# A change to a kernel

A Trainium2 kernel in Tile for eight cores. Each change is traced through the code before it is run; then its result is given, and at the end why.

## The inputs

From the reference program:

~~~python
D_MODEL = 1024
BATCH = 1
SEQ = 512
DEPTH = 2
GRID_W = 64
CTX_LEN = 256
EPS = 1e-6
N_REC = (DEPTH + 1) // 2
N_ATT = DEPTH // 2
A_HEADS = 4
A_KEY = 128
A_VAL = D_MODEL // (2 * A_HEADS)
A_QK = A_HEADS * A_KEY
A_V = A_HEADS * A_VAL
B_HEADS = 4
B_VAL = D_MODEL // (2 * B_HEADS)
B_KEY = B_VAL // 2
B_QK = B_HEADS * B_KEY
B_V = B_HEADS * B_VAL
B_GATE_RANK = 16
GLA_GATE_NORM = 16.0
LA_CHUNK = 32
REC_WIDTHS = (A_QK, A_QK, A_QK, A_V, A_V, B_QK, B_QK, B_V, B_GATE_RANK, B_GATE_RANK, B_V)
REC_IN = sum(REC_WIDTHS)
REC_OUT = A_V + B_V
C_HEAD_DIM = 64
C_HEADS = D_MODEL // C_HEAD_DIM
C_KV_HEADS = 4
C_Q = C_HEADS * C_HEAD_DIM
C_KV = C_KV_HEADS * C_HEAD_DIM
WINDOW = 128
ATT_BLOCK = 128
ROPE_BASE = 10000.0
FFN_HIDDEN = -(-(8 * D_MODEL) // (3 * 256)) * 256
kernel_name = 'hybrid_hgrn2_gla_swa_dit_block'
_drawn_inputs = setup_float32
def setup_float32(seed: int = 0) -> dict:
    key = jax.random.key(0)
    ks = jax.random.split(key, 19)
    def nrm(k, shape, fan_in, gain=1.0):
        return jax.random.normal(k, shape, jnp.float32) * (gain * fan_in ** -0.5)
    return {
        'x': jax.random.normal(ks[0], (BATCH, SEQ, D_MODEL), jnp.float32),
        'c': jax.random.normal(ks[1], (BATCH, D_MODEL), jnp.float32),
        'ctx': jax.random.normal(ks[2], (BATCH, CTX_LEN, D_MODEL), jnp.float32),
        'c_ctx': jax.random.normal(ks[3], (D_MODEL,), jnp.float32),
        'ada_w': nrm(ks[4], (DEPTH, D_MODEL, 6 * D_MODEL), D_MODEL, 0.5),
        'ada_b': 0.02 * jax.random.normal(ks[5], (DEPTH, 6 * D_MODEL), jnp.float32),
        'norm_g': 1.0 + 0.05 * jax.random.normal(ks[6], (DEPTH, 4, D_MODEL), jnp.float32),
        'rec_w_in': nrm(ks[7], (N_REC, D_MODEL, REC_IN), D_MODEL),
        'rec_w_out': nrm(ks[8], (N_REC, REC_OUT, D_MODEL), REC_OUT),
        'rec_lb_logits': 0.5 * jax.random.normal(ks[9], (N_REC + 1, 2, A_QK), jnp.float32),
        'rec_w_g2': nrm(ks[10], (N_REC, 2, B_GATE_RANK, B_QK), B_GATE_RANK),
        'rec_b_g2': 0.1 * jax.random.normal(ks[11], (N_REC, 2, B_QK), jnp.float32),
        'rec_gn_a': 1.0 + 0.05 * jax.random.normal(ks[12], (N_REC, A_VAL), jnp.float32),
        'rec_gn_b': 1.0 + 0.05 * jax.random.normal(ks[13], (N_REC, B_VAL), jnp.float32),
        'att_w_qkv': nrm(ks[14], (N_ATT, D_MODEL, C_Q + 2 * C_KV), D_MODEL),
        'att_w_o': nrm(ks[15], (N_ATT, C_Q, D_MODEL), C_Q),
        'att_sink': 0.5 * jax.random.normal(ks[16], (N_ATT, C_HEADS), jnp.float32),
        'ffn_w_in': nrm(ks[17], (DEPTH, D_MODEL, 2 * FFN_HIDDEN), D_MODEL),
        'ffn_w_out': nrm(ks[18], (DEPTH, FFN_HIDDEN, D_MODEL), FFN_HIDDEN),
    }
def setup_float32(seed=0):
    import zlib
    import numpy as np
    out = dict(_drawn_inputs(seed))
    spreads = {}
    factors = {'rec_lb_logits': 6.447,
     'rec_b_g2': 5.602,
     'rec_gn_a': 5.418,
     'rec_gn_b': 5.057,
     'att_sink': 8.0}
    for name, (base, spread) in spreads.items():
        noise = np.random.default_rng([zlib.crc32(name.encode()), seed]).standard_normal(out[name].shape)
        drawn = base * np.exp(spread * noise) if base else spread * noise
        out[name] = __import__('jax').numpy.asarray(drawn.astype(out[name].dtype))
    for name, factor in factors.items():
        out[name] = (out[name] * factor).astype(out[name].dtype)
    return out
def setup_inputs():
    return {k: jnp.asarray(v).astype(jnp.bfloat16) for k, v in setup_float32(0).items()}
~~~

## The kernel

This version passes the check below. Parts that the changes do not touch are left out, as marked.

~~~python
import numpy as np
import ml_dtypes
import concourse.bass as bass
from concourse import mybir
BF = mybir.dt.bfloat16
F32 = mybir.dt.float32
U16 = mybir.dt.uint16
A = mybir.AluOpType
AF = mybir.ActivationFunctionType
AX = mybir.AxisListType
G8 = [list(range(8))]
DBG = None
EPS = 1e-6
ALL = ("core_a", "core_b", "hbm")
PAIR = ("core_a", "core_b")
def input_shard_spec():
    return {
        "rec_lb_logits": (None, "hbm", PAIR),
        "rec_w_g2": (None, "hbm", None, PAIR),
        "rec_b_g2": (None, "hbm", PAIR),
        "ffn_w_out": (None, ALL, None),
    }
def bf(a):
    return np.ascontiguousarray(a).astype(ml_dtypes.bfloat16)
def make_consts():
# ... lines 26 to 38 left out
    c["cmask"] = np.ascontiguousarray(np.tile(m, (1, 6)))
# ... lines 40 to 76 left out
def kernel(tc, ins, outs):
# ... lines 78 to 84 left out
    def dbg(name, ap, dt=F32):
        if DBG is None or not isinstance(DBG, dict):
            return
        t = nc.dram_tensor("dbg_" + name, list(ap.shape), dt)
        nc.gpsimd.dma_start(out=t[:], in_=ap)
        DBG[name] = "dbg_" + name
    with tc.sbuf_pool(name="w", bufs=1) as wp, \
# ... lines 92 to 97 left out
        def lnexp():
            nc.scalar.preload_act_table_set("natural_log_exp_and_others")
        def b2():
            return p2.tile([128, 2, 512], F32, name="b2")
        def b1():
            return pp1.tile([128, 512], F32, name="b1")
        def keep(rhs, n):
            ps = b1()
            for _ in range(n):
                nc.tensor.matmul(ps[:, 0:rhs.shape[-1]], lhsT=ident, rhs=rhs, start=True, stop=True)
        def hold(dst, src):
            nc.gpsimd.tensor_copy(dst, src)
        def nodep(i, group):
            tc.declare_no_dep(i.ins, group=group, reason="the slots written are distinct")
        def b2h():
            return p2.tile([128, 2, 1024], BF, name="b2h", tag="b2")
        def b1h():
            return pp1.tile([128, 1024], BF, name="b1h", tag="b1")
        ld = nc.sync.dma_start
        lnexp()
        smc = sp.tile([16, 128], BF, name="smc")
        ld(out=smc[0:8, :], in_=ins["c"][0, :].rearrange("(a b) -> a b", a=8))
        ld(out=smc[8:16, :], in_=ins["c_ctx"][:].rearrange("(a b) -> a b", a=8))
        cs = wp.tile([128, 320], BF, name="cs")
        ld(out=cs[:], in_=cst["cst"][:, :])
# ... lines 123 to 126 left out
        W = ins["rec_w_in"]
        wlr = mp.tile([128, 8, 16], BF, name="wlr")
        ld(out=wlr[:], in_=W[0, :, ds(d * 16 + 3584, 16)].rearrange("(k p) c -> p k c", p=128))
        wg2 = mp.tile([16, 128], BF, name="wg2")
        gld(out=wg2[:, 0:64], in_=ins["rec_w_g2"][0, 0, :, :])
        gld(out=wg2[:, 64:128], in_=ins["rec_w_g2"][0, 0, :, :])
        ada = ins["ada_w"]
        adab = ins["ada_b"]
        aw0 = mp.tile([128, 8, 256], BF, name="aw0", tag="aw")
        ld(out=aw0[:], in_=ada[0, :, ds(pid * 256, 256)].rearrange("(k p) c -> p k c", p=128))
        ab0 = sp.tile([1, 256], BF, name="ab0")
        gld(out=ab0[:], in_=adab[0:1, ds(pid * 256, 256)])
        pb = wp.tile([128, 4], F32, name="pb")
        gld(out=pb[:], in_=cst["pb"][:, :])
        eps = pb[:, 3:4]
        sm = sp.tile([96, 128], BF, name="sm")
        nc.vector.memset(sm[:], 0.0)
        nc.scalar.dma_start(out=sm[0:64, :], in_=ins["norm_g"].rearrange("l n (a b) -> (l n a) b", b=128))
        perm = mp.tile([128, 128], BF, name="perm")
        ld(out=perm[:], in_=cst["perm"][ds(d, 1), :, :].rearrange("a p f -> (a p) f"))
        nc.scalar.dma_start(out=sm[80:82, :], in_=ins["rec_lb_logits"][:, 0, :])
        nc.scalar.dma_start(out=sm[82:83, :], in_=ins["rec_gn_a"][0:1, :])
        nc.scalar.dma_start(out=sm[83:84, :], in_=ins["rec_gn_b"][0:1, :])
        nc.scalar.dma_start(out=sm[84:85, 0:64], in_=ins["rec_b_g2"][0, :, :])
        nc.scalar.dma_start(out=sm[84:85, 64:128], in_=ins["rec_b_g2"][0, :, :])
        xu = wp.tile([128, 2, 6144], BF, name="xu", tag="wqkv")
        x_sb = xu[:, 0, :].rearrange("p (t c) -> p t c", t=6)
        uT = xu[:, 1, :].rearrange("p (k t) -> p k t", k=8)
        for t in range(2):
            ld(out=x_sb[:, t, :], in_=ins["ctx"][0, ds(d * (128 * (1 - 2 * t)) + t * 128, 128), :])
        for t in range(4):
            ld(out=x_sb[:, 2 + t, :], in_=ins["x"][0, ds(d * (128 * (3 - 2 * t)) + t * 128, 128), :])
        def wcol(name, off, n):
            t = mp.tile([128, 8, n], BF, name=name)
            ld(out=t[:], in_=W[0, :, ds(off, n)].rearrange("(k p) c -> p k c", p=128))
            return t
        def wsl(off, n):
            return W[0, :, ds(off, n)].rearrange("(k p) c -> p k c", p=128)
        xo = sp.tile([96, 1024], BF, name="xo")
        ld(out=xo[0:64, :], in_=ins["x"][0, ds(pid * 64, 64), :])
        ld(out=xo[64:96, :], in_=ins["ctx"][0, ds(pid * 32, 32), :])
        wz = wcol("wz", d * 512 + hh * 128 + 512, 128)
        wqk = mp.tile([128, 8, 128], BF, name="wqk")
        ld(out=wqk[:, :, 0:64], in_=wsl(hh * 64 + 2560, 64))
        ld(out=wqk[:, :, 64:128], in_=wsl(hh * 64 + 2816, 64))
        wq = wcol("wq", hh * 128, 128)
        wv = mp.tile([128, 8, 256], BF, name="wv")
        ld(out=wv[:, :, 0:128], in_=wsl(hh * 128 + 1536, 128))
        ld(out=wv[:, :, 128:256], in_=wsl(hh * 128 + 3072, 128))
        cmask = mp.tile([128, 768], U16, name="cmask")
        ld(out=cmask[:], in_=cst["cmask"][:, :])
        rst = mp.tile([128, 768], BF, name="rst")
        ld(out=rst[:], in_=cst["rst"][:, :])
        ab1 = sp.tile([1, 512], BF, name="ab1")
        ld(out=ab1[:], in_=adab[0:1, ds(pid * 512 + 2048, 512)])
        ab2 = wp.tile([1, 768], BF, name="ab2")
        ld(out=ab2[:], in_=adab[1:2, ds(pid * 768, 768)])
        aw1 = mp.tile([128, 8, 512], BF, name="aw1", tag="aw")
        ld(out=aw1[:], in_=ada[0, :, ds(pid * 512 + 2048, 512)].rearrange("(k p) c -> p k c", p=128))
        aw2 = wp.tile([128, 8, 768], BF, name="aw2", tag="wi")
        ld(out=aw2[:], in_=ada[1, :, ds(pid * 768, 768)].rearrange("(k p) c -> p k c", p=128))
        wg = wp.tile([128, 8, 1024], BF, name="wg", tag="wg")
        ld(out=wg[:, :, 0:512], in_=W[0, :, 2048:2560].rearrange("(k p) c -> p k c", p=128))
        ld(out=wg[:, :, 512:1024], in_=W[0, :, 3616:4128].rearrange("(k p) c -> p k c", p=128))
        rope = wp.tile([128, 2, 64], F32, name="rope")
        ld(out=rope[:], in_=cst["rope"][ds(pid, 1), :, :, :].rearrange("a p c t -> (a p) c t"))
        amask = wp.tile([128, 642], BF, name="amask")
        ld(out=amask[:], in_=cst["amask"][ds(pid, 1), :, :].rearrange("a p c -> (a p) c"))
        snk = wp.tile([128, 8], BF, name="snk")
        sk = ins["att_sink"][0, :].rearrange("(r e) -> e r", e=2)
        for e in range(2):
            ld(out=snk[e * 64:(e + 1) * 64, :], in_=sk[e:e + 1, :].to_broadcast([64, 8]))
        wout = wp.tile([128, 8, 1024], BF, name="wout", tag="wout")
        ld(out=wout[:], in_=ins["rec_w_out"][0].rearrange("(k p) c -> p k c", p=128))
        def ffn_load(l):
            wi = wp.tile([128, 8, 704], BF, name="wi%d" % l, tag="wi")
            fi = ins["ffn_w_in"]
            ld(out=wi[:, :, 0:352], in_=fi[l, :, ds(pid * 352, 352)].rearrange("(k p) c -> p k c", p=128))
            ld(out=wi[:, :, 352:704], in_=fi[l, :, ds(pid * 352 + 2816, 352)].rearrange("(k p) c -> p k c", p=128))
            return wi
        def ffn_load_out(l, mark=None):
            wo = wp.tile([128, 3, 1024], BF, name="wo%d" % l, tag="wo")
            if mark is not None:
                hold(wo[:, 0:3:2, 0:1], mark.unsqueeze(1).to_broadcast([128, 2, 1]))
            ld(out=wo[:, 0:2, :], in_=ins["ffn_w_out"][l, 0:256, :].rearrange("(k p) c -> p k c", p=128))
            ld(out=wo[0:96, 2, :], in_=ins["ffn_w_out"][l, 256:352, :])
            return wo
        ones = wp.tile([128, 128], BF, name="ones")
# ... lines 215 to 218 left out
        wlrT = mp.tile([16, 1024], BF, name="wlrT", tag="v")
        nc.vector.tensor_copy(wlrT[:], lrp[0:16, :])
        lgp = b2()
        for k in range(8):
            nc.tensor.matmul(lgp[:, k // 4, (k % 4) * 128:(k % 4 + 1) * 128], lhsT=wlrT[:, k * 128:(k + 1) * 128], rhs=wg2[:], start=True, stop=True)
        wgl = mp.tile([128, 8, 128], BF, name="wgl", tag="EB")
        nc.vector.tensor_copy(wgl[:].rearrange("p (a k) c -> p a (k c)", a=2), lgp[:])
        smp = b1h()
        nc.tensor.transpose(smp[:, 0:16], smc[:], ident[0:16, 0:16])
        e0 = sp.tile([128, 16], F32, name="e0")
        nc.scalar.activation(e0[:], smp[:, 0:16], AF.Exp, scale=-1.0)
        nc.vector.tensor_scalar(e0[:], e0[:], 1.0, None, A.add)
        nc.vector.reciprocal(e0[:], e0[:])
        s16 = wp.tile([128, 2, 8], BF, name="s16")
        nc.vector.tensor_tensor(s16[:].rearrange("p a b -> p (a b)"), smp[:, 0:16], e0[:], A.mult)
        def mods_mm(ps, parts):
            i = 0
            for (aw, ab, n, name) in parts:
                for c in range(n):
                    for k in range(8):
                        nc.tensor.matmul(ps[:, 2 * i:2 * i + 2], lhsT=aw[:, k, c * 128:(c + 1) * 128], rhs=s16[:, :, k],
                                         start=(k == 0), stop=False)
                    nc.tensor.matmul(ps[:, 2 * i:2 * i + 2], lhsT=ab[0:1, c * 128:(c + 1) * 128], rhs=ones[0:1, 0:2],
                                     start=False, stop=True)
                    i += 1
            return ps
        def mods_send(ps, parts):
            o = 0
            mo = wp.tile([128, 2 * sum(p[2] for p in parts)], F32, name="mo" + parts[0][3])
            views, sent = [], []
            for (aw, ab, n, name) in parts:
                al = wp.tile([128, 8, 2 * n], F32, name="ma" + name)
                sent.append((al, o, n))
                views.append(al[:].rearrange("p r (i v) -> p (r i) v", v=2))
                o += n
            nc.vector.tensor_copy(mo[:], ps[:, 0:2 * o])
            alls = [al[:] for (al, _, _) in sent]
            with tc.collective(replica_groups=G8, shared_outs=alls, sems=1) as cc:
                (sem,) = cc.sems
                inc = 0
                for (al, o, n) in sent:
                    inc = inc + cc.remote_dma_broadcast_einops(al[:], mo[:, 2 * o:2 * (o + n)], remote_sem=sem, repeat="R p f -> S p R f")
                cc.wait_inc(sem, inc, acquire=alls)
            return views
        def ng(l, n):
            return smt[:, (l * 4 + n) * 8:(l * 4 + n) * 8 + 8]
        def bc(ap, n):
            return ap.unsqueeze(2).to_broadcast([ap.shape[0], ap.shape[1], n])
        def gscale(sc, g, name, add1):
            t = wp.tile([128, 8, 2], F32, name=name)
            nc.vector.scalar_tensor_tensor(t[:], sc, 1.0 if add1 else 0.0, bc(g, 2), A.add, A.mult)
            return t
        def expand(src, name, n, pool=None, tag=None):
            t = (pool or wp).tile([128, 8, n], BF, name=name, tag="ex" + (tag or name))
            nc.gpsimd.tensor_copy(t[:, :, 0:64], src[:, :, 0:1].to_broadcast([128, 8, 64]))
            if n > 64:
                nc.gpsimd.tensor_copy(t[:, :, 64:96], src[:, :, 1:2].to_broadcast([128, 8, 32]))
            return t
        smp2 = b1h()
        nc.tensor.transpose(smp2[:, 0:96], sm[:], ident[0:96, 0:96])
        smt = wp.tile([128, 96], F32, name="smt")
        nc.scalar.copy(smt[:], smp2[:, 0:96])
        (m0a,) = mods_send(mods_mm(b1(), [(aw0, ab0, 2, "0a")]), [(aw0, ab0, 2, "0a")])
        B0 = m0a[:, 0:8, :]
        A0 = gscale(m0a[:, 8:16, :], ng(0, 0), "A0", True)
        lbt = sp.tile([128, 4], F32, name="lbt")
        nc.vector.tensor_tensor(lbt[:, 3:4], smt[:, 81:82], smt[:, 80:81], A.subtract)
        nc.scalar.activation(lbt[:, 0:1], lbt[:, 3:4], AF.Exp)
        nc.vector.tensor_scalar(lbt[:, 0:1], lbt[:, 0:1], 1.0, None, A.add)
        nc.vector.reciprocal(lbt[:, 0:1], lbt[:, 0:1])
        nc.vector.tensor_scalar(lbt[:, 1:2], lbt[:, 0:1], -1.0, 1.0, A.mult, A.add)
        nc.vector.tensor_scalar(lbt[:, 2:3], lbt[:, 0:1], 1.0, -1.0, A.mult, A.add)
        lb, oml, lbm1 = lbt[:, 0:1], lbt[:, 1:2], lbt[:, 2:3]
        nbg = wp.tile([128, 1], F32, name="nbg")
        nc.vector.tensor_scalar(nbg[:], smt[:, 84:85], -1.0, None, A.mult)
        keep(aw0[:, 0, :], 14)
        ss = sp.tile([128, 8], F32, name="ss")
        rs = sp.tile([128, 8], F32, name="rs")
        tl = [b2h(), b2h(), b2h(), b1h(), b1h()]
        up = [tl[k // 2][:, k % 2, :] if k < 6 else tl[k - 3] for k in range(8)]
        for g in range(3):
            t = 2 * g
            jk = sp.tile([128, 1024], BF, name="jk", tag="STA")
            nc.scalar.activation(jk[:], x_sb[:, t, :], AF.Square, accum_out=ss[:, t:t + 1])
            jk2 = sp.tile([128, 1024], BF, name="jk2", tag="STB")
# ... lines 304 to 306 left out
            for e in range(2):
                nc.vector.tensor_scalar(x_sb[:, t + e, :], x_sb[:, t + e, :], rs[:, t + e:t + e + 1], None, A.mult)
            for e in range(2):
                for k in range(8):
                    nc.tensor.transpose(up[k][:, (t + e) * 128:(t + e + 1) * 128], x_sb[:, t + e, k * 128:(k + 1) * 128], perm[:])
            for _ in range((12, 6, 8)[g]):
                nc.tensor.transpose(tl[4][:, 768:896], x_sb[:, t + 1, 0:128], perm[:])
        for k in (0, 1, 2, 3, 4, 5, 6, 7):
            ps = up[k]
            if k in (0, 2, 5):
                nc.scalar.activation(uT[:, k, 0:256], ps[:, 0:256], AF.Identity, bias=B0[:, k, 1:2], scale=A0[:, k, 1:2])
                nc.scalar.activation(uT[:, k, 256:768], ps[:, 256:768], AF.Identity, bias=B0[:, k, 0:1], scale=A0[:, k, 0:1])
            else:
                nc.vector.tensor_scalar(uT[:, k, 0:256], ps[:, 0:256], A0[:, k, 1:2], B0[:, k, 1:2], A.mult, A.add)
                nc.vector.tensor_scalar(uT[:, k, 256:768], ps[:, 256:768], A0[:, k, 0:1], B0[:, k, 0:1], A.mult, A.add)
        dbg("uT", uT, BF)
        def t2(name, dt=F32, n=384, tag=None):
            return sp.tile([128, 2, n], dt, name=name, tag=tag or name)
        def fl(t):
            return t[:].rearrange("p a b -> p (a b)")
        man = tc.manual_schedule(engines={mybir.EngineType.DVE})
        man.__enter__()
        pman = tc.manual_schedule(engines={mybir.EngineType.PE})
        pman.__enter__()
        gman = tc.manual_schedule(engines={mybir.EngineType.Pool})
        gman.__enter__()
        def pmm(ps, w, g, m=128, ks=range(8)):
            for k in ks:
                nc.tensor.matmul(ps[0:m, g, 0:384], lhsT=w[:, k, :], rhs=uT[:, k, g * 384:(g + 1) * 384],
                                 start=(k == 0), stop=(k == 7))
        def vproj(g):
            ps = b1()
            for e in range(2):
                t = 2 * g + e
                for k in range(8):
                    nc.tensor.matmul(ps[:, e * 256:(e + 1) * 256], lhsT=uT[:, k, t * 128:(t + 1) * 128], rhs=wv[:, k, :],
                                     start=(k == 0), stop=(k == 7))
            return ps
        def vevac(g, ps):
            h = slice(2 * g, 2 * g + 2)
            nc.scalar.copy(v[:, h, :].rearrange("p a b -> p (a b)"), ps[:])
            nc.gpsimd.tensor_copy(vm[0:64, h, 0, :], v[0:64, h])
            nc.gpsimd.tensor_copy(vm[64:128, h, 1, :], v[64:128, h])
        def scan(src, name):
            b = sp.tile([128, 12, 64], F32, name="b" + name, tag="ta")
            nc.vector.tensor_tensor_scan(b[:].rearrange("p a b -> p (a b)"), rst[:], fl(src), 0.0, A.mult, A.add)
            c = sp.tile([128, 12, 64], F32, name="c" + name)
            nc.vector.tensor_tensor(c[:], b[:], b[:, :, 31:32].to_broadcast([128, 12, 64]), A.subtract)
            dd = sp.tile([128, 12], F32, name="d" + name)
            nc.vector.tensor_tensor(dd[:, 0:11], c[:, 0:11, 63], b[:, 1:12, 31], A.add)
            return c, dd
        so = sp.tile([96, 4], F32, name="so")
        jo = sp.tile([96, 1024], BF, name="jo", tag="sq")
# ... lines 360 to 363 left out
        for (ps, w) in ((zp, wz), (xp, wgl)):
# ... lines 365 to 382 left out
        vm = mp.tile([128, 6, 2, 256], BF, name="vm")
        nc.gpsimd.memset(vm[:], 0.0)
        Rall = sp.tile([128, 2, 12, 128], BF, name="Rall")
        for a in range(2):
            nc.gpsimd.memset(Rall[:, a, 0, :], 0.0)
        ST = {}
# ... lines 389 to 394 left out
        v = mp.tile([128, 6, 256], BF, name="v", tag="v")
# ... lines 396 to 402 left out
        EB = t2("EB", BF)
        DA = sp.tile([128, 12], F32, name="DA")
        DB = sp.tile([128, 12], F32, name="DB")
# ... lines 406 to 410 left out
        kB = sp.tile([64, 2, 384], BF, name="kB")
        kTA = sp.tile([128, 6, 128], BF, name="kTA", tag="kTA")
        kTB = sp.tile([128, 6, 64], BF, name="kTB")
# ... lines 414 to 421 left out
        xon = sp.tile([96, 1024], BF, name="xon", tag="sq")
# ... lines 423 to 429 left out
        R = {"A": Rall[:, 0], "B": Rall[:, 1]}
        Q = {}
        U = {}
        def updates(base, nm, kd, kT, vo):
            ps = b2() if base == 0 else pp1.tile([128, 1, 512], F32, name="b1u", tag="b1")
            for t in range(base, min(base + 4, 6)):
                o = t - base
                nc.tensor.matmul(ps[0:kd, o // 2, (o % 2) * 256:(o % 2 + 1) * 256].rearrange("p (a b) -> p a b", b=128),
                                 lhsT=kT[:, t, :], rhs=vm[:, t, :, vo:vo + 128], start=True, stop=True)
            U[nm, base] = ps
        def chain(n, which="AB"):
            base = 0 if n < 8 else 4
            o = n - base * 2
            for (nm, kd, kT, D, vo) in heads:
                if nm not in which:
                    continue
                u = U[nm, base][0:kd, o // 4, (o % 4) * 128:(o % 4 + 1) * 128]
                q = sp.tile([128, 128], F32, name="Q" + nm, bufs=3)
                if n == 0:
                    nc.vector.tensor_copy(q[0:kd], u)
                else:
                    nc.vector.scalar_tensor_tensor(q[0:kd], Q[nm][0:kd], D[0:kd, n - 1:n], u, A.mult, A.add)
                Q[nm] = q
                if nm == "A" or n % 2 == 0:
                    nc.scalar.activation(R[nm][0:kd, n + 1, :], q[0:kd], AF.Copy, scale=D[0:kd, n:n + 1])
                else:
                    nc.gpsimd.tensor_scalar(R[nm][0:kd, n + 1, :], q[0:kd], D[0:kd, n:n + 1], None, A.mult)
        def score_mm(kd, kk, qq):
            ps = b2()
            for t in range(6):
                g, o = t // 3, (t % 3) * 128
                nc.tensor.matmul(ps[:, g, o:o + 128], lhsT=kk[0:kd, g, o:o + 128], rhs=qq[0:kd, g, o:o + 128], start=True, stop=True)
            return ps
        def score_mask(nm, ps):
            nc.vector.copy_predicated(ST[nm][:], cmask[:].rearrange("p (a b) -> p a b", a=2), ps[:, :, 0:384])
# ... lines 465 to 474 left out
        uo = sp.tile([128, 8, 96], BF, name="uo")
        ut = sp.tile([128, 8, 96], BF, name="ut", tag="qs")
        nc.scalar.copy(ut[:].rearrange("p a b -> p (a b)"), pso[:, 0:768])
        for (lo, hi, vv) in ((0, 64, 0), (64, 96, 1)):
            n = hi - lo
            nc.gpsimd.tensor_tensor(uo[:, :, lo:hi], ut[:, :, lo:hi], A0[:, :, vv:vv + 1].to_broadcast([128, 8, n]), A.mult)
            nc.gpsimd.tensor_tensor(uo[:, :, lo:hi], uo[:, :, lo:hi], B0[:, :, vv:vv + 1].to_broadcast([128, 8, n]), A.add)
        qp = b2()
        pmm(qp, wq, 0)
# ... lines 484 to 502 left out
        for g in range(2):
            nc.tensor.matmul(pk[0:64, g, 0:384], lhsT=sel, rhs=qkB[:, g, :], start=True, stop=True)
        sA = score_mm(128, ki, qd)
        chain(1, "B")
        vevac(2, v2)
        chain(2, "B")
        nc.scalar.copy(kB[:], pk[0:64, :, 0:384])
        p0b = [(aw1, ab1, 4, "0b")]
        mps = mods_mm(b1(), p0b)
        for n in range(3, 6):
            chain(n, "B")
        (m0b,) = mods_send(mps, p0b)
        score_mask("A", sA)
        chain(6, "B")
        chain(7, "B")
        updates(4, "A", 128, kTA, 0)
        updates(4, "B", 64, kTB, 128)
        sB = score_mm(64, kB, qkB)
# ... lines 521 to 524 left out
        st = sp.tile([128, 8, 192], BF, name="st")
        oo = [b2(), b2()]
        for _ in range(7):
            nc.tensor.matmul(oo[0][:, 0, 0:384], lhsT=ident, rhs=wv[:, 0:2, :].rearrange("p a b -> p (a b)")[:, 0:384], start=True, stop=True)
        qs_ = {"A": qd, "B": qkB}
        def odst(t, a):
            if t < 2:
                return oo[t][:, 1, a * 128:(a + 1) * 128]
            return oo[(t - 2) // 2][:, 0, a * 256 + (t % 2) * 128:a * 256 + (t % 2 + 1) * 128]
        for t in range(6):
            for a, (nm, kd, kT, D, vo) in enumerate(heads):
                g, o = t // 3, (t % 3) * 128
                nc.tensor.matmul(odst(t, a), lhsT=v[:, t, vo:vo + 128], rhs=ST[nm][:, g, o:o + 128], start=True, stop=False)
                for e in range(2):
                    nc.tensor.matmul(odst(t, a)[:, e * 64:(e + 1) * 64], lhsT=R[nm][0:kd, 2 * t + e, :],
# ... lines 540 to 543 left out
                cp(st[:, 4 * i:4 * i + 4, lo:lo + 2 * n].rearrange("p b (a t) -> p b a t", a=2), src.rearrange("p (a b t) -> p b a t", a=2, t=n))
        rvs_ = [sp.tile([128, 8, 192], BF, name="rv%d" % i) for i in range(2)]
        with tc.collective(replica_groups=G8, shared_outs=[rvs_[0][:], rvs_[1][:]], sems=1) as cc:
            inc = cc.remote_dma_broadcast_einops(rvs_[0][:], st[:], remote_sem=cc.sems[0], rearrange="R p S f -> S p R f")
            inc = inc + cc.remote_dma_broadcast_einops(rvs_[1][:], st[:, ::-1, :], remote_sem=cc.sems[0], rearrange="R p S f -> S p R f")
            cc.wait_inc(cc.sems[0], inc, acquire=[rvs_[0][:], rvs_[1][:]])
        gp = b2()
        for f in range(8):
            for k in range(8):
                nc.tensor.matmul(gp[:, f // 4, (f % 4) * 96:(f % 4 + 1) * 96], lhsT=wg[:, k, f * 128:(f + 1) * 128], rhs=uo[:, k, :],
                                 start=(k == 0), stop=(k == 7))
        gs = t2("gs", tag="ta")
        nc.scalar.activation(gs[:], gp[:, :, 0:384], AF.Sigmoid)
        lnexp()
        X = wp.tile([128, 8, 96], F32, name="X")
        xt = b1h()
        for k in range(8):
            nc.tensor.transpose(xt[:, k * 96:(k + 1) * 96], xo[:, k * 128:(k + 1) * 128], ident[0:96, 0:96])
        nc.scalar.copy(X[:].rearrange("p a b -> p (a b)"), xt[:, 0:768])
        p1 = [(aw2, ab2, 6, "1")]
        mps = mods_mm(b1(), p1)
        keep(wg[:, 0, 0:512], 2)
        gman.__exit__(None, None, None)
        wqkv = wp.tile([128, 8, 1536], BF, name="wqkv", tag="wqkv")
        ld(out=wqkv[:], in_=ins["att_w_qkv"][0].rearrange("(k p) c -> p k c", p=128))
        wi0 = ffn_load(0)
        wo0 = ffn_load_out(0)
        yo = sp.tile([128, 8, 96], F32, name="yo", tag="tf")
        ysq = sp.tile([128, 2, 384], BF, name="ysq", tag="EB")
        rr = t2("rr", tag="tg")
        yg = t2("yg", tag="te")
        yT = sp.tile([128, 8, 96], BF, name="yT", tag="qs")
        yof = yo[:].rearrange("p (a f) t -> p a (f t)", a=2)
        gn = b2()
        gt = t2("gt", tag="sg")
        for a in range(2):
            for (o, n, lo) in ((0, 32, 64), (64, 64, 0)):
                r5 = [rvs_[e][:, :, o:o + 2 * n].rearrange("p (h e) (a t) -> p a h e t", e=2, t=n)[:, a, :, e, :] for e in range(2)]
                nc.vector.tensor_tensor(yo[:, a * 4:(a + 1) * 4, lo:lo + n], r5[0], r5[1][:, :, ::-1], A.add)
            nc.vector.tensor_tensor(ysq[:, a, :], yof[:, a, :], yof[:, a, :], A.mult)
            nc.tensor.matmul(gn[:, a, 0:384], lhsT=ones[:], rhs=ysq[:, a, :], start=True, stop=True)
        for a in range(2):
            nc.vector.scalar_tensor_tensor(gt[:, a, :], gp[:, a, 0:384], smt[:, 82 + a:83 + a], gs[:, a, :], A.mult, A.mult)
            nc.vector.tensor_tensor(yg[:, a, :], yof[:, a, :], gt[:, a, :], A.mult)
            nc.scalar.activation(rr[:, a, :], gn[:, a, 0:384], AF.Ln, scale=1.0 / 128, bias=eps)
            nc.scalar.activation(rr[:, a, :], rr[:, a, :], AF.Exp, scale=-0.5)
        keep(wout[:, 0, 0:512], 6)
        for a in range(2):
            nc.vector.tensor_tensor(yT[:, 4 * a:4 * a + 4, :].rearrange("p f t -> p (f t)"), yg[:, a, :], rr[:, a, :], A.mult)
        M1 = gscale(m0b[:, 0:8, :], ng(0, 1), "M1", False)
        A2 = gscale(m0b[:, 16:24, :], ng(0, 2), "A2", True)
        M2 = gscale(m0b[:, 24:32, :], ng(0, 3), "M2", False)
        M1x, A2x, B2x, M2x = expand(M1, "M1x", 96), expand(A2, "A2x", 96), expand(m0b[:, 8:16, :], "B2x", 96), expand(M2, "M2x", 96)
        y2 = [b2(), b2()]
        for dt in range(8):
            for f in range(8):
                nc.tensor.matmul(y2[dt // 4][:, 0, (dt % 4) * 96:(dt % 4 + 1) * 96], lhsT=wout[:, f, dt * 128:(dt + 1) * 128], rhs=yT[:, f, :],
                                 start=(f == 0), stop=(f == 7))
        def rstd(src, n, name):
            ps = b1()
            for k in range(8):
                nc.tensor.matmul(ps[:, 0:n], lhsT=ones[:], rhs=src[:, k * n:(k + 1) * n], start=(k == 0), stop=(k == 7))
            r0 = sp.tile([128, n], F32, name="rsl" + name)
            r = sp.tile([128, n], BF, name="rst" + name)
            nc.scalar.activation(r0[:], ps[:, 0:n], AF.Ln, scale=1.0 / 1024, bias=eps)
            nc.scalar.activation(r[:], r0[:], AF.Exp, scale=-0.5)
            return r[:].unsqueeze(1).to_broadcast([128, 8, n])
        def resid(ps, n, Mx, Xin, name, dt=F32):
            s = sp.tile([128, 8, n], BF, name="rsq")
            w = sp.tile([128, 8, n], BF, name="rw")
            w2 = sp.tile([128, 8, n], BF, name="rw2")
            Xn = wp.tile([128, 8, n], dt, name="X" + name)
            fh = lambda t, i: t[:, 4 * i:4 * i + 4, :].rearrange("p f t -> p (f t)")
            for i in range(2):
                nc.scalar.activation(fh(s, i), ps[i][:, 0, 0:4 * n], AF.Square)
            for i in range(2):
                nc.vector.tensor_tensor(fh(w, i), ps[i][:, 0, 0:4 * n], fh(Mx, i), A.mult)
            r = rstd(s[:].rearrange("p a b -> p (a b)"), n, name + "a")
            if dt == F32:
                keep(w[:, 4:8, :].rearrange("p a b -> p (a b)"), 7)
            for i in range(2):
                h = slice(4 * i, 4 * i + 4)
                nc.vector.tensor_tensor(w2[:, h], w[:, h], r[:, h], A.mult)
            for i in range(2):
                h = slice(4 * i, 4 * i + 4)
                nc.vector.tensor_tensor(Xn[:, h], Xin[:, h], w2[:, h], A.add)
            return Xn
        def norm(Xn, n, Ax, Bx, name):
            s = sp.tile([128, 8, n], BF, name="nsq")
            w = sp.tile([128, 8, n], BF, name="nw")
            w2 = sp.tile([128, 8, n], BF, name="nw2")
            hs = sp.tile([128, 8, n], BF, name="h" + name)
            for i in range(2):
                h = slice(4 * i, 4 * i + 4)
                nc.scalar.activation(s[:, h], Xn[:, h], AF.Square)
                nc.vector.tensor_tensor(w[:, h], Xn[:, h], Ax[:, h], A.mult)
            r = rstd(s[:].rearrange("p a b -> p (a b)"), n, name + "b")
            keep(w[:, 4:8, :].rearrange("p a b -> p (a b)"), 6)
            for i in range(2):
                h = slice(4 * i, 4 * i + 4)
                nc.vector.tensor_tensor(w2[:, h], w[:, h], r[:, h], A.mult)
            for i in range(2):
                h = slice(4 * i, 4 * i + 4)
                nc.vector.tensor_tensor(hs[:, h], w2[:, h], Bx[:, h], A.add)
            return hs
        def ffn(h, n, wi, wo, name, after=None):
            ha = [sp.tile([128, 8, 4, n], BF, name="ha%s%d" % (name, i), tag="ha%d" % i) for i in range(2)]
# ... lines 651 to 659 left out
            N = rg * n
            nc.scalar.preload_act_table(AF.Silu)
            keep(h[:, 0:4, :].rearrange("p a b -> p (a b)"), 10 if n == 96 else 8)
            act = sp.tile([128, 3, 8 * n], BF, name="act" + name, tag="act")
            for m in range(3):
                mw = 128 if m < 2 else 96
                gps = [b2() for _ in range(2)]
                for gr in ([[0, 1]] if m == 0 and ng_ == 2 else [[g] for g in range(ng_)]):
                    for kh in range(2):
                        for (ps, off) in ((gps[0], 0), (gps[1], 352)):
                            for g in gr:
                                for k in range(4 * kh, 4 * kh + 4):
                                    nc.tensor.matmul(ps[0:mw, g, 0:N].rearrange("p (r t) -> p r t", t=n), lhsT=wi[:, k, off + m * 128:off + m * 128 + mw],
                                                     rhs=ha[kh][:, g * rg:(g + 1) * rg, k - 4 * kh, :], start=(k == 0), stop=(k == 7))
                for g in range(ng_):
                    sl = sp.tile([128, N], BF, name="sl" + name, tag="sl", bufs=3)
                    nc.scalar.activation(sl[0:mw], gps[0][0:mw, g, 0:N], AF.Silu)
                    nc.vector.tensor_tensor(act[0:mw, m, g * N:(g + 1) * N], gps[1][0:mw, g, 0:N], sl[0:mw], A.mult)
                if m == 0 and after is not None:
                    after(act[:, 0, 0:1])
            lnexp()
            pieces = ((0, 4), (4, 6), (6, 8))
            Ps, rvs = [], []
            for (lo, hi) in pieces:
                Ps.append(sp.tile([128, 8, hi - lo, n], BF, name="P%s%d" % (name, lo), tag="P%d" % lo))
                rvs.append(sp.tile([128, 8, (hi - lo) * n], BF, name="rv%s%d" % (name, lo), tag="rv%d" % lo))
            alls = [rv[:] for rv in rvs]
            with tc.collective(replica_groups=G8, shared_outs=alls, sems=3) as cc:
                incs = []
                for c, (lo, hi) in enumerate(pieces):
                    P = Ps[c]
# ... lines 691 to 708 left out
            for c, (lo, hi) in enumerate(pieces):
                o = (lo % 4) * n
                if c == 1:
                    keep(act[:, 0, 0:384], 4)
                for r in range(8):
                    nc.tensor.matmul(yps[lo // 4][:, 0, o:o + (hi - lo) * n], lhsT=ident, rhs=rvs[c][:, r, :], start=(r == 0), stop=(r == 7))
            return yps
        X1 = resid(y2, 96, M1x, X[:], "1")
        mix.__exit__(None, None, None)
        late = tc.sbuf_pool(name="late", bufs=1, reuse_waits="tile")
        fp = late.__enter__()
        sp = fp
        dbg("X1", X1[:])
        rq = fp.tile([128, 4, 2, 128], BF, name="rq")
        nc.gpsimd.memset(rq[:], 0.0)
        am0 = fp.tile([128, 8, 321], BF, name="am0")
        nc.gpsimd.tensor_copy(am0[:, :, 0:320], amask[:, 0:320].unsqueeze(1).to_broadcast([128, 8, 320]))
        nc.gpsimd.tensor_copy(am0[:, :, 320:321], snk[:].unsqueeze(2))
        h0 = norm(X1, 96, A2x, B2x, "0")
        wao = wp.tile([128, 8, 1024], BF, name="wao", tag="wout")
        def load_wao(mark):
            hold(wao[:, 0:8:4, 0:1], mark.unsqueeze(1).to_broadcast([128, 2, 1]))
            ao = ins["att_w_o"][0].rearrange("(p two j e) c -> p two e j c", p=2, two=2, j=4)
            for p in range(2):
                for e in range(2):
                    ld(out=wao[e * 64:(e + 1) * 64, p * 4:(p + 1) * 4, :], in_=ao[p, e])
        (m1,) = mods_send(mps, p1)
        A3 = gscale(m1[:, 8:16, :], ng(1, 0), "A3", True)
        M3 = gscale(m1[:, 16:24, :], ng(1, 1), "M3", False)
        A4 = gscale(m1[:, 32:40, :], ng(1, 2), "A4", True)
        M4 = gscale(m1[:, 40:48, :], ng(1, 3), "M4", False)
        A3x, B3x = expand(A3, "A3x", 96), expand(m1[:, 0:8, :], "B3x", 96)
        M3x, A4x, B4x = expand(M3, "M3x", 64, wp, "M1x"), expand(A4, "A4x", 64, wp, "A2x"), expand(m1[:, 24:32, :], "B4x", 64, wp, "B2x")
        f0 = ffn(h0, 96, wi0, wo0, "f0", load_wao)
        wqp = wp.tile([128, 8, 1024], BF, name="wqp", tag="wg")
        for p in range(2):
            for e in range(2):
                nc.vector.tensor_copy(wqp[:, :, p * 512:(p + 1) * 512].rearrange("p k (j two e) -> p k j two e", two=2, e=64)[:, :, :, e, :],
                                      wqkv[:, :, (2 * p + e) * 256:(2 * p + e + 1) * 256].rearrange("p k (j e) -> p k j e", e=64))
        wi1 = ffn_load(1)
        X2 = resid(f0, 96, M2x, X1[:], "2")
        M4x = expand(M4, "M4x", 64, wp, "M2x")
        wo1 = ffn_load_out(1, X2[:, 4, 0:1])
        h1 = norm(X2, 96, A3x, B3x, "1")
        kvp = b1()
        for f in range(4):
            for k in range(8):
                nc.tensor.matmul(kvp[:, f * 96:(f + 1) * 96], lhsT=wqkv[:, k, 1024 + f * 128:1024 + (f + 1) * 128], rhs=h1[:, k, :],
                                 start=(k == 0), stop=(k == 7))
        qp = b2()
        def qproj(f):
            for k in range(8):
                nc.tensor.matmul(qp[:, 0, f * 64:(f + 1) * 64], lhsT=wqp[:, k, f * 128:(f + 1) * 128], rhs=h1[:, k, 0:64], start=(k == 0), stop=(k == 7))
        qproj(0)
        qproj(1)
        qb = sp.tile([128, 8, 64], BF, name="qb")
        kvl = sp.tile([128, 4, 64], BF, name="kvl")
        kvc = sp.tile([128, 4, 32], BF, name="kvc")
        kb = sp.tile([128, 2, 64], BF, name="kb")
        kvp = kvp[:, 0:384].rearrange("p (f t) -> p f t", t=96)
        cosb = lambda n: rope[:, 0:1, :].to_broadcast([128, n, 64])
        sinb = lambda n: rope[:, 1:2, :].to_broadcast([128, n, 64])
        k1 = sp.tile([128, 2, 64], F32, name="k1")
        k2 = sp.tile([128, 2, 64], F32, name="k2")
        nc.vector.tensor_copy(kb[:], kvp[:, 0:2, 0:64])
        nc.vector.tensor_copy(kvl[:, 2:4, :], kvp[:, 2:4, 0:64])
        nc.scalar.copy(kvc[:], kvp[:, :, 64:96])
        swk = b1()
        nc.tensor.matmul(swk[:, 0:128], lhsT=rot, rhs=kb[:].rearrange("p a b -> p (a b)"), start=True, stop=True)
        for f in range(2, 8):
            qproj(f)
# ... lines 780 to 783 left out
        sw = b2()
        nc.tensor.matmul(sw[:, 0, :], lhsT=rot, rhs=qb[:].rearrange("p a b -> p (a b)"), start=True, stop=True)
        keep(qb[:].rearrange("p a b -> p (a b)"), 4)
        KL = fp.tile([128, 4, 8, 64], BF, name="KL")
        KC = fp.tile([128, 4, 8, 32], BF, name="KC")
# ... lines 789 to 793 left out
        q1 = sp.tile([128, 8, 64], F32, name="q1")
        q2 = sp.tile([128, 8, 64], F32, name="q2")
# ... lines 796 to 802 left out
        def kwin(f, lo, n):
            return KL[:, f].rearrange("p r t -> p (r t)")[:, ds(half * 128 + lo, n)]
        Vr = fp.tile([128, 2, 5, 128], BF, name="Vr")
        Vl = fp.tile([128, 2, 5, 128], BF, name="Vl")
# ... lines 807 to 809 left out
        nm = sp.tile([128, 8], F32, name="nm")
        dn = sp.tile([128, 8], F32, name="dn")
        rd = sp.tile([128, 8], F32, name="rd")
        oT = sp.tile([128, 2, 256], BF, name="oT")
        Kl = fp.tile([128, 2, 640], BF, name="Kl")
        nc.scalar.copy(Kl[:, :, 0:384], KL[:, 0:2].rearrange("p f r t -> p f (r t)")[:, :, ds(half * 128, 384)])
        nc.vector.tensor_copy(Kl[:, :, 384:640], KC[:, 0:2].rearrange("p f r t -> p f (r t)"))
        def hd(r):
            g, jj = r // 2, r % 2
            return g // 2, slice((g % 2) * 64, (g % 2) * 64 + 64), jj
        Pqs = {}
        def att_scores(r):
            p = hd(r)[0]
            lt = rq[:, 2 * p + r % 2, (r // 2) % 2, :]
            ps = b2()
            for b in range(2):
                nc.tensor.matmul(ps[:, b, 0:321], lhsT=ident, rhs=am0[:, r, :] if b == 0 else amask[:, 321:642], start=True, stop=False)
                nc.tensor.matmul(ps[:, b, 0:320], lhsT=lt, rhs=Kl[:, p, b * 320:(b + 1) * 320], start=False, stop=True)
            sc = slice(r, r + 1)
            nc.vector.reduce_max(nm[:, sc], ps[:, :, 0:321], axis=AX.XY, negate=True)
            Pq = sp.tile([128, 2, 321], BF, name="Pq", bufs=4)
            nc.scalar.activation(Pq[:], ps[:, :, 0:321], AF.Exp, bias=nm[:, sc], accum_out=dn[:, sc])
            Pqs[r] = Pq
        Pns, PTs, pts, pvs = {}, {}, {}, {}
        def att_norm(r):
            sc = slice(r, r + 1)
            nc.vector.reciprocal(rd[:, sc], dn[:, sc])
            Pns[r] = sp.tile([128, 2, 320], BF, name="Pn", bufs=3)
            nc.vector.tensor_scalar(Pns[r][:], Pqs[r][:, :, 0:320], rd[:, sc], None, A.mult)
        def att_transpose(r):
            pts[r] = b1h()
            for kt in range(5):
                nc.tensor.transpose(pts[r][:, kt * 128:(kt + 1) * 128], Pns[r][:].rearrange("p a b -> p (a b)")[:, kt * 128:(kt + 1) * 128], ident)
        def att_evac(r):
            PTs[r] = sp.tile([128, 640], BF, name="PT", bufs=3)
            (nc.scalar.copy if r % 2 == 0 else nc.vector.tensor_copy)(PTs[r][:], pts[r][:, 0:640])
        def att_values(r):
            p = hd(r)[0]
            pvs[r] = b1()
            for kt in range(5):
                nc.tensor.matmul(pvs[r][:, 0:128], lhsT=Vr[:, p, kt, :], rhs=PTs[r][:, kt * 128:(kt + 1) * 128], start=(kt == 0), stop=(kt == 4))
        def att_out(r):
            p, pr, jj = hd(r)
            nc.scalar.copy(oT[pr, p, jj * 128:(jj + 1) * 128], pvs[r][pr, 0:128])
# ... lines 854 to 875 left out
        for dt in range(8):
            for f in range(8):
                nc.tensor.matmul(ya[dt // 4][:, 0, (dt % 4) * 64:(dt % 4 + 1) * 64], lhsT=wao[:, f, dt * 128:(dt + 1) * 128], rhs=oT[:, f // 4, (f % 4) * 64:(f % 4 + 1) * 64],
                                 start=(f == 0), stop=(f == 7))
        X3 = resid(ya, 64, M3x, X2[:, :, 0:64], "3")
        dbg("X3", X3[:])
        h2 = norm(X3, 64, A4x, B4x, "2")
        f1 = ffn(h2, 64, wi1, wo1, "f1")
        X4 = resid(f1, 64, M4x, X3[:], "4", BF)
        fa = [wp.tile([64, 8, 512], BF, name="fa%d" % i, tag=("wqkv", "wg")[i]) for i in range(2)]
        with tc.collective(replica_groups=G8, shared_outs=[fa[0][:], fa[1][:]], sems=2) as cc:
            incs = []
            for i in range(2):
# ... lines 889 to 891 left out
                fo = sp.tile([64, 512], BF, name="fo%d" % i)
# ... lines 893 to 903 left out
~~~

## The check

Each version is built for the chip and then run in the instruction-level simulator with its race detector on. The run must end, and the outputs must be finite and agree with the reference within bounds. A version can fail by a data race, a semaphore race, a deadlock, NaN or inf, wrong values, a read of memory that it has not written, or a refusal by the build. The simulator fills memory that was never written with NaN and refuses most reads of bytes that still belong to an earlier tile. Tile gives a tile its slot at its first write; tiles of one tag take their slots in the order in which the code first writes them, while other ready work may be reordered; a deadlock over slots is found when the kernel is built. The race detector takes semaphore waits and drains, with what follows from them, as order. Queue order serves between TensorE's matmuls and transposes, except in the row-tile case below; on another engine it does not order a compute instruction's write after an earlier compute instruction's read, whatever the distance. It also counts as data races, when nothing orders them, two engines on one PSUM bank and 32-partition quadrant, reads included; two matmuls from different row tiles of one tiling mode into one bank and quadrant; and two Pool instructions in which different Q7 cores both read or both write the same 16 partitions, the cores being counted from each operand's start partition. A wait on an engine's compute instruction covers its earlier compute instructions. Most reads of SBUF or PSUM bytes last written under another tensor's name are refused, padding included.

## Change 1, to the kernel above

~~~diff
--- before.py
+++ after.py
@@ -198,8 +198,10 @@
             ld(out=snk[e * 64:(e + 1) * 64, :], in_=sk[e:e + 1, :].to_broadcast([64, 8]))
         wout = wp.tile([128, 8, 1024], BF, name="wout", tag="wout")
         ld(out=wout[:], in_=ins["rec_w_out"][0].rearrange("(k p) c -> p k c", p=128))
-        def ffn_load(l):
+        def ffn_load(l, mark=None):
             wi = wp.tile([128, 8, 704], BF, name="wi%d" % l, tag="wi")
+            if mark is not None:
+                hold(wi[:, 0, 0:704:352], mark.to_broadcast([128, 2]))
             fi = ins["ffn_w_in"]
             ld(out=wi[:, :, 0:352], in_=fi[l, :, ds(pid * 352, 352)].rearrange("(k p) c -> p k c", p=128))
             ld(out=wi[:, :, 352:704], in_=fi[l, :, ds(pid * 352 + 2816, 352)].rearrange("(k p) c -> p k c", p=128))
@@ -279,8 +281,6 @@
         smt = wp.tile([128, 96], F32, name="smt")
         nc.scalar.copy(smt[:], smp2[:, 0:96])
         (m0a,) = mods_send(mods_mm(b1(), [(aw0, ab0, 2, "0a")]), [(aw0, ab0, 2, "0a")])
-        B0 = m0a[:, 0:8, :]
-        A0 = gscale(m0a[:, 8:16, :], ng(0, 0), "A0", True)
         lbt = sp.tile([128, 4], F32, name="lbt")
         nc.vector.tensor_tensor(lbt[:, 3:4], smt[:, 81:82], smt[:, 80:81], A.subtract)
         nc.scalar.activation(lbt[:, 0:1], lbt[:, 3:4], AF.Exp)
@@ -292,6 +292,8 @@
         nbg = wp.tile([128, 1], F32, name="nbg")
         nc.vector.tensor_scalar(nbg[:], smt[:, 84:85], -1.0, None, A.mult)
         keep(aw0[:, 0, :], 14)
+        man = tc.manual_schedule(engines={mybir.EngineType.DVE})
+        man.__enter__()
         ss = sp.tile([128, 8], F32, name="ss")
         rs = sp.tile([128, 8], F32, name="rs")
         tl = [b2h(), b2h(), b2h(), b1h(), b1h()]
@@ -311,6 +313,8 @@
                     nc.tensor.transpose(up[k][:, (t + e) * 128:(t + e + 1) * 128], x_sb[:, t + e, k * 128:(k + 1) * 128], perm[:])
             for _ in range((12, 6, 8)[g]):
                 nc.tensor.transpose(tl[4][:, 768:896], x_sb[:, t + 1, 0:128], perm[:])
+        B0 = m0a[:, 0:8, :]
+        A0 = gscale(m0a[:, 8:16, :], ng(0, 0), "A0", True)
         for k in (0, 1, 2, 3, 4, 5, 6, 7):
             ps = up[k]
             if k in (0, 2, 5):
@@ -324,8 +328,6 @@
             return sp.tile([128, 2, n], dt, name=name, tag=tag or name)
         def fl(t):
             return t[:].rearrange("p a b -> p (a b)")
-        man = tc.manual_schedule(engines={mybir.EngineType.DVE})
-        man.__enter__()
         pman = tc.manual_schedule(engines={mybir.EngineType.PE})
         pman.__enter__()
         gman = tc.manual_schedule(engines={mybir.EngineType.Pool})
@@ -511,7 +513,6 @@
         mps = mods_mm(b1(), p0b)
         for n in range(3, 6):
             chain(n, "B")
-        (m0b,) = mods_send(mps, p0b)
         score_mask("A", sA)
         chain(6, "B")
         chain(7, "B")
@@ -547,6 +548,7 @@
             inc = cc.remote_dma_broadcast_einops(rvs_[0][:], st[:], remote_sem=cc.sems[0], rearrange="R p S f -> S p R f")
             inc = inc + cc.remote_dma_broadcast_einops(rvs_[1][:], st[:, ::-1, :], remote_sem=cc.sems[0], rearrange="R p S f -> S p R f")
             cc.wait_inc(cc.sems[0], inc, acquire=[rvs_[0][:], rvs_[1][:]])
+        (m0b,) = mods_send(mps, p0b)
         gp = b2()
         for f in range(8):
             for k in range(8):
@@ -560,14 +562,8 @@
         for k in range(8):
             nc.tensor.transpose(xt[:, k * 96:(k + 1) * 96], xo[:, k * 128:(k + 1) * 128], ident[0:96, 0:96])
         nc.scalar.copy(X[:].rearrange("p a b -> p (a b)"), xt[:, 0:768])
-        p1 = [(aw2, ab2, 6, "1")]
-        mps = mods_mm(b1(), p1)
         keep(wg[:, 0, 0:512], 2)
         gman.__exit__(None, None, None)
-        wqkv = wp.tile([128, 8, 1536], BF, name="wqkv", tag="wqkv")
-        ld(out=wqkv[:], in_=ins["att_w_qkv"][0].rearrange("(k p) c -> p k c", p=128))
-        wi0 = ffn_load(0)
-        wo0 = ffn_load_out(0)
         yo = sp.tile([128, 8, 96], F32, name="yo", tag="tf")
         ysq = sp.tile([128, 2, 384], BF, name="ysq", tag="EB")
         rr = t2("rr", tag="tg")
@@ -582,12 +578,18 @@
                 nc.vector.tensor_tensor(yo[:, a * 4:(a + 1) * 4, lo:lo + n], r5[0], r5[1][:, :, ::-1], A.add)
             nc.vector.tensor_tensor(ysq[:, a, :], yof[:, a, :], yof[:, a, :], A.mult)
             nc.tensor.matmul(gn[:, a, 0:384], lhsT=ones[:], rhs=ysq[:, a, :], start=True, stop=True)
+        wqkv = wp.tile([128, 8, 1536], BF, name="wqkv", tag="wqkv")
+        hold(wqkv[:, 0, 0:1], yo[:, 0, 0:1])
+        ld(out=wqkv[:], in_=ins["att_w_qkv"][0].rearrange("(k p) c -> p k c", p=128))
+        wi0 = ffn_load(0)
+        wo0 = ffn_load_out(0)
         for a in range(2):
             nc.vector.scalar_tensor_tensor(gt[:, a, :], gp[:, a, 0:384], smt[:, 82 + a:83 + a], gs[:, a, :], A.mult, A.mult)
             nc.vector.tensor_tensor(yg[:, a, :], yof[:, a, :], gt[:, a, :], A.mult)
             nc.scalar.activation(rr[:, a, :], gn[:, a, 0:384], AF.Ln, scale=1.0 / 128, bias=eps)
             nc.scalar.activation(rr[:, a, :], rr[:, a, :], AF.Exp, scale=-0.5)
-        keep(wout[:, 0, 0:512], 6)
+        p1 = [(aw2, ab2, 6, "1")]
+        mps = mods_mm(b1(), p1)
         for a in range(2):
             nc.vector.tensor_tensor(yT[:, 4 * a:4 * a + 4, :].rearrange("p f t -> p (f t)"), yg[:, a, :], rr[:, a, :], A.mult)
         M1 = gscale(m0b[:, 0:8, :], ng(0, 1), "M1", False)
@@ -745,10 +747,8 @@
             for e in range(2):
                 nc.vector.tensor_copy(wqp[:, :, p * 512:(p + 1) * 512].rearrange("p k (j two e) -> p k j two e", two=2, e=64)[:, :, :, e, :],
                                       wqkv[:, :, (2 * p + e) * 256:(2 * p + e + 1) * 256].rearrange("p k (j e) -> p k j e", e=64))
-        wi1 = ffn_load(1)
         X2 = resid(f0, 96, M2x, X1[:], "2")
         M4x = expand(M4, "M4x", 64, wp, "M2x")
-        wo1 = ffn_load_out(1, X2[:, 4, 0:1])
         h1 = norm(X2, 96, A3x, B3x, "1")
         kvp = b1()
         for f in range(4):
@@ -817,6 +817,8 @@
         def hd(r):
             g, jj = r // 2, r % 2
             return g // 2, slice((g % 2) * 64, (g % 2) * 64 + 64), jj
+        wi1 = ffn_load(1, Kl[:, 0, 0:1])
+        wo1 = ffn_load_out(1, Kl[:, 0, 0:1])
         Pqs = {}
         def att_scores(r):
             p = hd(r)[0]
~~~

### Trace

1. Hunks in order.
   - `ffn_load` gains `mark`: a Pool write at `wi` columns 0 and 352.
   - `B0`/`A0` move below the transposes, and DVE manual scheduling starts before `ss`.
   - `mods_send(mps, p0b)` moves from before `score_mask("A", sA)` to after the `rvs_` collective; its `b1` tile `mps` is held longer.
   - `p1`/`mods_mm` (reading `aw2`, tag "wi"), `wqkv`, `wi0`, `wo0` move below the `gn` matmuls, with `wqkv` getting a hold from `yo`; `keep(wout…, 6)` goes.
   - `wi1`, `wo1` move to after `Kl`, marked by `Kl[:, 0, 0:1]`.

2. `hold(wi[:, 0, 0:704:352], mark.to_broadcast([128, 2]))`: the indices are 0 and 352, so [128,2] on both sides, SBUF to SBUF, legal for Pool. The loads write 0:352 and 352:704, so each follows the hold through an overlapping write. `Kl` columns 0:384 come from `nc.scalar.copy` before the mark is read. `wi1` takes `wi0`'s slot after f0's matmuls; `wo1` likewise. Closed.

3. Is `A0` or `B0` used before the new definition? The readers are the `uT` evacuations and the `uo` products, all below it. `m0a` is a persistent `wp` tile. The DVE order is now normalise, `A0`, evacuate; the transposes wait only on `x_sb` and `perm`, not on `A0`. No cycle appears among the printed lines (304 to 306 are unseen).

4. `wi0` is now written in code order before `mods_mm(b1(), p1)` reads `aw2`, both tag "wi". Does the load overwrite `aw2`? A release depends on all accessors, so `wi0`'s first write waits for those matmuls. They need `aw2`, `ab2`, `s16` and a `b1` slot, none of which comes from `wi0`. It is delay only. `hold(wqkv[:, 0, 0:1], yo[:, 0, 0:1])` reads the bytes written by the `yo` adds, and `xu`, the earlier tile, has its last reads before. Closed.

5. How many `b1` slots exist? A `b2` tile is 2×512×4 = 4096 bytes, two banks; a `b1` is 2048, one bank. `tl = [b2h(), b2h(), b2h(), b1h(), b1h()]` keeps all five live until the evacuations. That is 3×2 + 2 = 8 banks, all of PSUM by the Trainium skill's PSUM page. Hence three `b2` slots and exactly two `b1` slots.

6. The `b1` tag around the moved send. `v2` is freed by `vevac(2, v2)`. `mps = mods_mm(b1(), p0b)` takes slot 0. `updates(4, "A", …)` makes `b1u` with `tag="b1"` and takes slot 1. `updates(4, "B", …)` makes another `b1u`: it needs slot 0 or slot 1 freed.
   Before the change `nc.vector.tensor_copy(mo[:], ps[:, 0:2 * o])` freed slot 0 before chain 6. Now that copy is DVE work after the collective, and DVE is in `manual_schedule`, so it follows every chain and `score_mask` traced earlier.

7. Can slot 1 free instead? `U["A", 4]` is read by `chain(n)` for n = 8, 9, 10: o = 8-8 = 0, then 1, then 2, with `R` index n+1 = 9, 10, 11, the last of 12. Those calls lie in the left-out lines 521 to 524, as must `score_mask("B", sB)`.
   With the default `which="AB"`, trip n = 8 does head A, then head B, reading `U["B", 4]`. DVE stops there: it waits for `updates(4, "B")`; PE waits for a slot; slot 1 needs chains 9 and 10 of A behind on DVE, and slot 0 needs the `mo` copy further behind. A cycle.

8. Other orders of those lines: if `score_mask("B", sB)` stands first, `sB` is PE work after `updates(4, "B")` in the manual PE order, so DVE also stops. Only all of A's trips 8 to 10 before any B work would let slot 1 free and break the cycle. The hidden order is not known; `chain`'s default and four lines holding both heads and the mask favour the interleaved form.

9. The later `mps` for `p1`: one slot held until `mods_send(mps, p1)`, while `keep` and `rstd` take the other slot in turn, each freed by PE or ACT. This does not cycle.

10. Forecast: the one serious fault is the `b1` slot cycle among `mps`, `U["A", 4]` and `U["B", 4]` under manual DVE and PE orders, found at build. The remaining doubt is the unseen order of lines 521 to 524. No race or wrong value was found ahead of it.

Verdict before the run: it deadlocks (chance of passing: 10 in 100).

### Result

The version deadlocked.

~~~text
concourse.bass_interp.DeadlockException: Deadlock detected!
Tile wi0_935 (needed by I-936, InstDMACopy from kernel.py::206) is waiting for a slot of tag 'wi' of pool 'w' (bufs=1); all of that tag's slots are held by aw2_172.
Tile b1u_741 (needed by I-742, InstMatmult from kernel.py::439) is waiting for a slot of tag 'b1' of pool 'p1' (bufs=2); all of that tag's slots are held by b1_685, b1u_738.
If the tiles on a line above must be live at the same time, raise bufs= for their tag or give some of them another tag.
Core 0, ins I-743, InstMatmult from kernel.py::439 deadlocked waiting for instruction I-742, InstMatmult from kernel.py::439 to start in instruction I-743
Core 0, ins I-745, InstMatmult from kernel.py::463 deadlocked waiting for instruction I-743, InstMatmult from kernel.py::439 to start in instruction I-745
Core 0, ins I-746, InstMatmult from kernel.py::463 deadlocked waiting for instruction I-745, InstMatmult from kernel.py::463 to start in instruction I-746
Core 0, ins I-747, InstMatmult from kernel.py::463 deadlocked waiting for instruction I-746, InstMatmult from kernel.py::463 to start in instruction I-747
Core 0, ins I-749, InstMatmult from kernel.py::463 deadlocked waiting for instruction I-748, InstMatmult from kernels/tile_own_f
~~~

## Trying a fix

Steps 6 and 7 found this cycle. I-742, in `updates` (line 439), needs b1u_741; likely b1_685 is the moved send's `mps` and b1u_738 is `U["A", 4]`. Line 463 is `score_mm` behind it. The wi0_935 line follows: the p1 matmuls that free aw2_172 are stuck behind I-742. The message is cut.

~~~diff
--- before.py
+++ after.py
@@ -245,7 +245,13 @@
                     i += 1
             return ps
-        def mods_send(ps, parts):
+        def mods_copy(ps, parts):
+            w = 2 * sum(p[2] for p in parts)
+            mo = wp.tile([128, w], F32, name="mo" + parts[0][3])
+            nc.vector.tensor_copy(mo[:], ps[:, 0:w])
+            return mo
+        def mods_send(ps, parts, mo=None):
             o = 0
-            mo = wp.tile([128, 2 * sum(p[2] for p in parts)], F32, name="mo" + parts[0][3])
+            if mo is None:
+                mo = mods_copy(ps, parts)
             views, sent = [], []
             for (aw, ab, n, name) in parts:
@@ -254,5 +260,4 @@
                 views.append(al[:].rearrange("p r (i v) -> p (r i) v", v=2))
                 o += n
-            nc.vector.tensor_copy(mo[:], ps[:, 0:2 * o])
             alls = [al[:] for (al, _, _) in sent]
             with tc.collective(replica_groups=G8, shared_outs=alls, sems=1) as cc:
@@ -514,4 +519,5 @@
         for n in range(3, 6):
             chain(n, "B")
+        mo0b = mods_copy(mps, p0b)
         score_mask("A", sA)
         chain(6, "B")
@@ -549,5 +555,5 @@
             inc = inc + cc.remote_dma_broadcast_einops(rvs_[1][:], st[:, ::-1, :], remote_sem=cc.sems[0], rearrange="R p S f -> S p R f")
             cc.wait_inc(cc.sems[0], inc, acquire=[rvs_[0][:], rvs_[1][:]])
-        (m0b,) = mods_send(mps, p0b)
+        (m0b,) = mods_send(None, p0b, mo0b)
         gp = b2()
         for f in range(8):
~~~

The copy of 8 PSUM columns again precedes `score_mask("A", sA)` in DVE order, so one of the two `b1` slots is free before chain 6, while the send stays after the `rvs_` collective. The same `mo` tile is used, so no space is added. The p1 matmuls can then run and release `aw2` to `wi0`. The risk is a fault hidden later, in the delayed loads or the reordered collectives. Chance of passing: 77 in 100.

The patched version passed the check.

The run confirms the cause: with `mo0b` copied before `score_mask("A", sA)`, every wait for a slot of 'b1' or 'wi' is met. This cures the fault and keeps change 1, the late send included, except that the copy to `mo` is back in its earlier place; the patched version was not run on a chip. By the printed code the copy could also stand after `chain(7, "B")`, since chains below 8 read base 0; that placement was not run. The order of lines 521 to 524, on which steps 7 and 8 rest, remains unseen.

## Why change 1 failed

The rule that decides the case is that a tile waits for a slot of its tag until every use of an earlier tile in a slot is done. The manual DVE order is in the code. Before change 1, the copy to `mo` inside `mods_send` stood ahead of `score_mask("A", sA)`, so the slot came free without any work on the second set of updates.

On a chip. The build stops while the instructions are being ordered, so no program exists and nothing reaches a chip.

The trace in hindsight. The forecast was right, and steps 5 to 7 decided it: the two-slot count of step 5 is confirmed by "bufs=2".

Step 3, "the transposes wait only on `x_sb` and `perm`", is false: they write `up`, so they also wait for the PSUM slots of `tl`. Step 4's list "`aw2`, `ab2`, `s16` and a `b1` slot" omits `ones`, read by the bias matmul; its "delay only" survives, since the patched version keeps that order of `wi0` and the `p1` matmuls.

Steps 7 and 8 rested on left-out lines and a guess at their order; the message settles that both slots stayed held. Step 9's finding that the later `mps` does not cycle is borne out: the patched version still copies it inside `mods_send(mps, p1)`, in the same place.

To carry over. When a send is moved later in a manually ordered engine stream, check whether the last use that frees a slot moves with it, and count the tiles of that tag needed before the new position.
